# A change to a kernel

A Trainium2 kernel in Tile. Each change is traced through the code before it is run; then its result is given, and at the end why.

## The inputs

From the reference program:

~~~python
D_MODEL = 1024
BATCH = 1
SEQ = 512
DEPTH = 2
HEAD_DIM = 64
N_Q_HEADS = 8
N_KV_HEADS = 2
GQA_GROUP = N_Q_HEADS // N_KV_HEADS
ATTN_WIDTH = N_Q_HEADS * HEAD_DIM
KV_WIDTH = N_KV_HEADS * HEAD_DIM
N_CONV_GROUPS = 8
CONV_WIDTH = N_CONV_GROUPS * HEAD_DIM
MIX_WIDTH = ATTN_WIDTH + CONV_WIDTH
CONV_K = 3
WINDOW = 128
BLOCK = 128
D_FF = 2816
NORM_EPS = 1e-6
Q_END = ATTN_WIDTH
K_END = Q_END + KV_WIDTH
V_END = K_END + KV_WIDTH
CB_END = V_END + CONV_WIDTH
CC_END = CB_END + CONV_WIDTH
CH_END = CC_END + CONV_WIDTH
IN_WIDTH = CH_END
kernel_name = "hybrid_macaron_swa_shortconv"
_drawn_inputs = setup_inputs
def setup_inputs(seed: int = 0) -> dict:
    key = jax.random.key(seed)
    ks = jax.random.split(key, 20)
    f32 = jnp.float32
    def w(k, shape, fan_in):
        return jax.random.normal(k, shape, f32) * (fan_in ** -0.5)
    def gain(k, shape):
        return 1.0 + 0.05 * jax.random.normal(k, shape, f32)
    return {
        "x": jax.random.normal(ks[0], (BATCH, SEQ, D_MODEL), f32),
        "ffn1_norm": gain(ks[1], (DEPTH, D_MODEL)),
        "ffn1_wg": w(ks[2], (DEPTH, D_MODEL, D_FF), D_MODEL),
        "ffn1_wu": w(ks[3], (DEPTH, D_MODEL, D_FF), D_MODEL),
        "ffn1_wd": w(ks[4], (DEPTH, D_FF, D_MODEL), D_FF),
        "mix_norm": gain(ks[5], (DEPTH, D_MODEL)),
        "w_in": w(ks[6], (DEPTH, D_MODEL, IN_WIDTH), D_MODEL),
        "conv_w": w(ks[7], (DEPTH, CONV_K, CONV_WIDTH), CONV_K),
        "attn_sink": 0.5 * jax.random.normal(ks[8], (DEPTH, N_Q_HEADS), f32),
        "w_out": w(ks[9], (DEPTH, MIX_WIDTH, D_MODEL), MIX_WIDTH),
        "ffn2_norm": gain(ks[10], (DEPTH, D_MODEL)),
        "ffn2_wg": w(ks[11], (DEPTH, D_MODEL, D_FF), D_MODEL),
        "ffn2_wu": w(ks[12], (DEPTH, D_MODEL, D_FF), D_MODEL),
        "ffn2_wd": w(ks[13], (DEPTH, D_FF, D_MODEL), D_FF),
        "final_norm": gain(ks[14], (D_MODEL,)),
    }
def setup_inputs(seed=0):
    import zlib
    import numpy as np
    out = dict(_drawn_inputs(seed))
    spreads = {}
    factors = {'attn_sink': 5.274}
    for name, (base, spread) in spreads.items():
        noise = np.random.default_rng([zlib.crc32(name.encode()), seed]).standard_normal(out[name].shape)
        drawn = base * np.exp(spread * noise) if base else spread * noise
        out[name] = __import__('jax').numpy.asarray(drawn.astype(out[name].dtype))
    for name, factor in factors.items():
        out[name] = (out[name] * factor).astype(out[name].dtype)
    return out
~~~

## The kernel

This version passes the check below. Parts that the changes do not touch are left out, as marked.

~~~python
from contextlib import ExitStack, nullcontext
import concourse.bass as bass
import concourse.tile as tile
from concourse import mybir
from concourse.masks import make_identity
from concourse._compat import with_exitstack
F32 = mybir.dt.float32
F32R = mybir.dt.float32r
BF16 = mybir.dt.bfloat16
U16 = mybir.dt.uint16
I32 = mybir.dt.int32
AF = mybir.ActivationFunctionType
ALU = mybir.AluOpType
P = 128
D = 1024
S = 512
DEPTH = 2
HD = 64
NH = 8
NKV = 2
FF = 2816
KC = D // P
NT = S // P
EPS = 1e-6
FAR = -3.0e38
H = S // 2
INNER = (
    ("p", 0), ("d", (0,)), ("w", 1), ("w", 3), ("w", 5), ("w", 7), ("w", 9), ("s", 1), ("s", 5),
    ("d", (9, 10)),
)
LAST = INNER[:-2] + (("e", 5),)
FORMS = ("a11", "a12", "s2", "s3", "s1", "a22", "s4")
END_FORMS = ("a11", "s2", "s3", "s1", "a12", "a22", "s4")
END_LOADS = ("a11", "s1", "s3", "a12", "a22")
END = (
    ("x", "b11", (0, 0, 1)), ("x", "t2", (1, 0, -1)), ("y", "t3", (1, 1, 1)), ("x", "t1", (1, 1, -1)),
    ("w", "b21", (0, 0, 1)), ("y", "t4", (1, 0, 1)), ("x", "b22", (0, 1, 1)),
)
SHARES = ((0, 0, 1), (0, 0, 1), (1, 0, -1), (1, 1, 1), (1, 1, -1), (1, 0, 1), (0, 1, 1))
SENT_AT = {3: (0, 0), 4: (1, 1), 5: (1, 0)}
BACK_AT = {4: ((0, 0), (0, 1)), 5: ((1, 0),)}
FINAL_AT = {4: (), 5: (4, 5)}
STREAM_BACK_AT = {9: 0, 11: 1, 16: 2, 18: 3}
SCORES_AT = (5, 6, 7, 8, 9, 10, 12, 13)
SEND_AT = {7: 1, 9: 3, 11: 5}
TURN_AT = (6, 9, 8, 11, 10, 13, 14, 15)
VALUES_AT = (7, 10, 9, 12, 11, 14, 15, 16)
WARM = 3
XT_TAGS = ("sc", "aux", "aux", "mm", "sc", "sc", "aux", "aux")
OPEN = 3
SPLIT_AHEAD = 2
LOAD_AHEAD = 4
CHAINS = (
    ("x", "b11", True), ("w", "b21", True), ("x", "t2", False), ("y", "t3", True),
    ("x", "t1", False), ("y", "t4", False), ("x", "b22", False),
)
@with_exitstack
def trunk_kernel(
    ctx: ExitStack,
    tc: tile.TileContext,
    x: bass.AP,
    ffn1_norm: bass.AP,
    ffn1_wg: bass.AP,
    ffn1_wu: bass.AP,
    ffn1_wd: bass.AP,
    mix_norm: bass.AP,
    w_in: bass.AP,
    conv_w: bass.AP,
    attn_sink: bass.AP,
    w_out: bass.AP,
    ffn2_norm: bass.AP,
    ffn2_wg: bass.AP,
    ffn2_wu: bass.AP,
    ffn2_wd: bass.AP,
    final_norm: bass.AP,
    out: bass.AP,
):
    nc = tc.nc
    pe, act, dve = (mybir.EngineType.PE, mybir.EngineType.Activation, mybir.EngineType.DVE)
    const = ctx.enter_context(tc.tile_pool(name="const", bufs=1))
    xpool = ctx.enter_context(tc.tile_pool(name="xpool", bufs=1))
    wpool = ctx.enter_context(tc.tile_pool(name="wpool", bufs=1))
    work = ctx.enter_context(tc.tile_pool(name="work", bufs=1))
    ps = ctx.enter_context(tc.tile_pool(name="ps", bufs=1, space=bass.MemoryType.PSUM))
    def psum(tag, shape, name):
        return ps.tile(shape, F32, tag=tag, bufs={"mm": 4, "sc": 2, "aux": 2}[tag], name=name)
    def g2(name, dt=F32, shape=(P, S)):
        return work.tile(list(shape), dt, tag="g2", bufs=14, name=name)
    def g8(name, dt=F32R, shape=(P, 2, 2, S)):
        return work.tile(list(shape), dt, tag="g8", bufs=4, name=name)
    def parts_of(name):
        t = g8(name)
        return t[:, 0], t[:, 1]
    def stock(name, dt=F32, shape=(P, KC, P)):
        return wpool.tile(list(shape), dt, tag="raw", bufs=8, name=name)
    def form(name, dt=F32R, shape=(P, KC // 2, H)):
        return xpool.tile(list(shape), dt, tag="xf", bufs=14, name=name)
    def small(name, n=NT, dt=F32):
        return work.tile([P, n], dt, tag="small", bufs=16, name=name)
    def f32(ap):
        return ap.bitcast(F32)
    def words(ap):
        return ap.bitcast(U16).rearrange("p (n two) -> p two n", two=2)
    def lay_apart(src, name):
        halves = g2(f"halves_{name}", U16, (P, 2, S))
        nc.scalar.copy(halves, words(src))
        return halves
    zero = const.tile([P, S], BF16, name="zero")
    nc.vector.memset(zero, 0.0)
    idle = psum("sc", [P, S], "idle")
    def spin(n, into=idle):
        for _ in range(n):
            nc.tensor.matmul(into, zero[:, :P], zero, start=True, stop=True)
    spin(WARM)
    NROW = 16 + 2 * 16 + 24
    rows = [work.tile([n, P], F32, tag=f"rows{n}", bufs=1, name=f"rows{n}") for n in (16, NROW - 16)]
    sink = const.tile([P, DEPTH * NH], F32, name="sink")
    def load_rest():
        for i, w in enumerate((mix_norm, ffn2_norm)):
            nc.sync.dma_start(
                rows[1][16 * i : 16 * i + 16, :], w.rearrange("l (c p) -> (l c) p", p=P)
            )
        nc.sync.dma_start(rows[1][32:56, :], conv_w.rearrange("l k (c p) -> (l k c) p", p=P))
        nc.sync.dma_start(sink, attn_sink.rearrange("l h -> (l h)").partition_broadcast(P))
    ident = const.tile([P, P], F32, name="ident")
    make_identity(nc, ident)
    ones = const.tile([P, P], F32, name="ones")
    nc.gpsimd.memset(ones, 1.0)
    ones_r = const.tile([P, P], F32R, name="ones_r")
    nc.gpsimd.tensor_copy(ones_r, ones)
    par = const.tile([P, NROW], F32, name="par")
    def turn_rows(i):
        n = rows[i].shape[0]
        rp = psum("aux", [P, n], f"par_ps{i}")
        nc.tensor.transpose(rp, rows[i], ident[:n, :n])
        nc.scalar.copy(par[:, 16 * i : 16 * i + n], rp)
    def gain_of(i, c):
        at = 16 * (i % 3) + 8 * (i // 3) + c
        return par[:, at : at + 1]
    def conv_of(l, k, c):
        at = 48 + 12 * l + 4 * k + c
        return par[:, at : at + 1]
# ... lines 143 to 145 left out
    roomy = set()
    state = {"raw": 0, "split": 0, "group": 0, "late": None}
    def add_unit(*unit):
        units.append(unit)
        return len(units) - 1
    def rows_of(src, k0, kc, col, wide):
        return src[k0 * P : (k0 + kc) * P, col : col + wide].rearrange("(k p) n -> p k n", p=P)
    def load(r, n, a, b):
        src, k0, _, col, wide = units[n][0]
        nc.sync.dma_start(r[:, a:b, :], rows_of(src, k0 + a, b - a, col, wide))
    def need_raw(u):
        while state["raw"] <= min(u, len(units) - 1):
            n = state["raw"]
            _, _, kc, _, wide = units[n][0]
            name, shape = f"raw_{n}", (P, kc, wide)
            r = form(name, F32, shape) if n in roomy else stock(name, shape=shape)
            if n >= OPEN:
                load(r, n, 0, kc)
            for more in units[n][1:]:
                nc.gpsimd.dma_start(out=r, in_=rows_of(*more), accum_op=ALU.add)
            raw_of[n] = r
            state["raw"] += 1
    def split(hi, lo, raw, eng=nc.vector):
        return nc.scalar.copy(hi, raw), eng.tensor_sub(lo, raw, f32(hi))
    def split_far(hi, lo, raw):
        nc.scalar.activation(lo, raw, AF.Copy, scale=-1.0)
        nc.scalar.copy(hi, raw)
        return nc.gpsimd.dma_start(out=f32(lo), in_=raw, accum_op=ALU.add)
    def need_split(g):
        while state["split"] <= min(g, len(order) - 1):
# ... lines 176 to 204 left out
            hi = wpool.tile(shape, F32R, tag="wh", bufs=3, name=f"wh_{n}")
            lo = wpool.tile(shape, F32R, tag="wl", bufs=3, name=f"wl_{n}")
# ... lines 207 to 230 left out
    def take_split(ahead=SPLIT_AHEAD):
        n = state["group"]
        state["group"] += 1
        need_split(n + ahead)
        return n, *split_of.pop(n)
    def group(rhs, between=None, own=None, order=range(KC), tag="mm"):
        n, hi, lo = own or take_split()
        acc = psum(tag, [P, S], f"acc_{n}")
        order = order[: len(rhs)]
        first, last = order[0], order[-1]
        late = n == OPEN
# ... lines 242 to 252 left out
    def abreast(kc):
        return max(1, KC // kc) if kc in (2, 4) else 1
    def level(n, hi, lo, rhs, wide):
        accs = [psum("mm", [P, S], f"acc_{n}_{j}") for j in range(wide)]
        cols = [slice(j * P, (j + 1) * P) for j in range(wide)]
        for k, (xh, xl) in enumerate(rhs):
            for j in range(wide):
                nc.tensor.matmul(accs[j], hi[:, k, cols[j]], xh, start=k == 0, stop=False)
                nc.tensor.matmul(accs[j], lo[:, k, cols[j]], xh, start=False, stop=False)
            for j in range(wide):
                nc.tensor.matmul(
                    accs[j], hi[:, k, cols[j]], xl, start=False, stop=k + 1 == len(rhs)
                )
        return accs
    def halves_of(n, wide, last):
        blocks = list(range(0, n, wide))
        return blocks[len(blocks) // 2 :] + blocks[: len(blocks) // 2] if last else blocks
    def down(rhs, fresh=False, last=False):
        wide = abreast(len(rhs))
        for c in halves_of(KC, wide, last):
            n, hi, lo = take_split()
            if fresh and c == 0:
                yield from enumerate(level(n, hi, lo, rhs, wide))
                continue
            for j in range(wide):
                cols = slice(j * P, (j + 1) * P)
                own = (f"{n}_{j}", hi[:, :, cols], lo[:, :, cols])
                tag = ("sc", "sc", "aux", "aux")[j] if fresh else "mm"
                yield c + j, group(rhs, own=own, tag=tag)
    def plan():
        def cols(src, k0, kc, n, how=None, last=False):
            wide = abreast(kc)
            for b in halves_of(n, wide, last):
                order.append((add_unit((src, k0, kc, b * P, wide * P)), how))
        def plain(wg, wu, b):
            for w in (wg, wu):
                for j in range(2):
                    order.append((add_unit((w, 0, KC, (2 * b + j) * P, P)), None))
        def seven(at, how):
            u = len(units)
            for what in (((0, 0),), ((1, 0), (1, 1)), ((0, 1),), ((1, 0), (0, 0)), ((1, 1),)):
                for h in range(2):
                    add_unit(*(at(o, j, h) for o, j in what))
            order.extend((u, (what, h, how(what, h))) for what in FORMS for h in range(2))
# ... lines 297 to 336 left out
    MIX_COLS = (2, 0, 1, 5, 7, 3, 6, 8, 4)
    plan()
    xpair = [xpool.tile([P, 2, S], F32, tag=f"x{c}", name=f"x{c}") for c in range(KC // 2)]
    xs = [xpair[c // 2][:, c % 2, :] for c in range(KC)]
    eps = const.tile([P, 1], F32, name="eps")
    nc.gpsimd.memset(eps, EPS)
    def newton(out, guess, mean):
        nc.vector.tensor_mul(out, guess, guess)
        nc.vector.scalar_tensor_tensor(mean, mean, -0.5, out, op0=ALU.mult, op1=ALU.mult)
        nc.vector.scalar_tensor_tensor(out, mean, 1.5, guess, op0=ALU.add, op1=ALU.mult)
    class Norm:
        def __init__(self, i):
            self.i = i
            self.h = [None] * KC
            self.acc = None
            self.inv = None
            self.full = []
            self.seven = Seven(self.full, room_g8, f"{i}")
            self.make, self.forms = self.seven.make, self.seven.forms
            self.pairs = {}
            self.begun = set()
            self.order = range(KC)
        def take(self, c, src=None):
            xc = xs[c] if src is None else src
            g = gain_of(self.i, c)
            if c % 2 == 0:
                self.pair = [form(f"x{n}_{self.i}_{c}", shape=(P, 2, S)) for n in "hl"]
            hi, lo = (t[:, c % 2, :] for t in self.pair)
            self.h[c] = (hi, lo)
            nc.scalar.activation(hi, xc, AF.Copy, scale=g)
            nc.vector.scalar_tensor_tensor(lo, xc, g, f32(hi), op0=ALU.mult, op1=ALU.subtract)
        def square(self, c):
            if self.acc is None:
                self.acc = work.tile([P, S], F32, tag="nacc", bufs=1, name=f"nacc_{self.i}")
                nc.scalar.activation(self.acc, xs[c], AF.Square)
                return
            sq = work.tile([P, S], F32, tag="nsq", bufs=2, name=f"nsq_{self.i}_{c}")
            nc.scalar.activation(sq, xs[c], AF.Square)
            nc.vector.tensor_add(self.acc, self.acc, sq)
        def take_half(self, o, t):
# ... lines 377 to 390 left out
            if self.acc is None:
                self.acc = work.tile([P, S], F32, tag="nacc", bufs=1, name=f"nacc_{self.i}")
            acc = self.acc[:, at]
            for m in range(2 * o, 2 * o + 2):
                sq = work.tile([P, 2, H], F32, tag="nsq", bufs=2, name=f"nsq_{self.i}_{m}_{t}")
# ... lines 396 to 402 left out
        def parts(self):
            hi, lo = g2(f"sqh_{self.i}", F32R), g2(f"sql_{self.i}", F32R)
            split(hi, lo, self.acc)
            return hi, lo
        def groups(self, n, accs=()):
            accs = list(accs) or [group(self.h, order=self.order)]
            parts = None if self.inv else self.parts()
            while len(accs) < n:
                due = parts and len(accs) == 1
                accs.append(
                    group(self.h, lambda k, hi, lo: due and k == 2 and self.factors(parts))
                )
            return accs
        def factors(self, parts):
# ... lines 417 to 420 left out
            self.inv = work.tile([P, S], F32, tag="inv", bufs=2, name=f"inv_{i}")
# ... lines 422 to 427 left out
            newton(self.inv, r, v)
        def scale(self, halves=(0, 1)):
            for half in halves:
                self.full.append(g8(f"hf_{self.i}_{half}", F32, (P, KC // 2, S)))
                for c in range(4 * half, 4 * half + 4):
                    nc.vector.scalar_tensor_tensor(
                        self.full[half][:, c % 4, :],
                        xs[c],
                        gain_of(self.i, c),
                        self.inv,
                        op0=ALU.mult,
                        op1=ALU.mult,
                    )
    class Seven:
        def __init__(self, full, room, name, far=()):
            self.full, self.room, self.name, self.forms = full, room, name, {}
            self.far = far
# ... lines 445 to 487 left out
    def room_g8(name):
        t = g8(f"sums_{name}", F32, (P, 2, KC // 2, H))
        return t[:, 0], t[:, 1]
    def room_form(name):
        return [form(f"sum{n}_{name}", F32) for n in range(2)]
# ... lines 493 to 497 left out
    xin = [xin[n // 2][:, n % 2] for n in range(4)]
    def load_x(tp, c0, n, queue=nc.sync):
        half, j = divmod(c0, NT)
        queue.dma_start(
            xin[2 * half + tp][:, :, j * P : (j + n) * P],
            x[0, 2 * tp * P : 2 * (tp + 1) * P, c0 * P : (c0 + n) * P].rearrange(
                "(t p) d -> p t d", p=P
            ),
        )
# ... lines 507 to 526 left out
    tps = [None] * KC
    def turn_x(c):
        half, j = divmod(c, NT)
        tps[c] = psum(XT_TAGS[c], [P, S], f"xt_{c}")
        for t in range(NT):
            nc.tensor.transpose(
                tps[c][:, t * P : (t + 1) * P],
                xin[2 * half + t // 2][:, t % 2, j * P : (j + 1) * P],
                ident,
            )
    def copy_x(c, eng=nc.vector):
        (eng.copy if eng is nc.scalar else eng.tensor_copy)(xs[c], tps[c])
    def squares(n):
        for t in range(2):
            at = n // 2 * NT + n % 2 * 2 + t
            nc.scalar.activation(
                g2(f"xsq_{n}_{t}"), xin[n][:, t, :], AF.Square, accum_out=s8[:, at : at + 1]
            )
    first = [
        tuple(wpool.tile([P, KC, P], F32R, tag=f"w{p}", bufs=3, name=f"w{p}_{n}") for p in "hl")
# ... lines 547 to 549 left out
    def own(n, a, b):
        hi, lo = first[n]
        split(hi[:, a:b, :], lo[:, a:b, :], (r0, r1, r2)[n][:, a:b, :])
# ... lines 553 to 636 left out
    bias_f = const.tile([P, NH * P], F32, name="bias")
    bias = bias_f.bitcast(BF16).rearrange("p (h k) -> p h k", h=NH)
    def bias_steps():
        made = {}
        def masks():
            di = g2("dist_i", I32, (P, 2 * P))
            nc.gpsimd.iota(di, pattern=[[-1, 2 * P]], base=P, channel_multiplier=1)
            df = work.tile([P, 2 * P], F32, tag="nsq", bufs=2, name="dist")
            nc.vector.tensor_copy(df, di)
            m0 = work.tile([P, 2 * P], F32, tag="nsq", bufs=2, name="mask0")
            m1 = g2("mask1", F32, (P, 2 * P))
            nc.vector.tensor_scalar(m0, df, 0.0, FAR, op0=ALU.is_lt, op1=ALU.mult)
            nc.vector.tensor_scalar(m1, df, float(P), FAR, op0=ALU.is_ge, op1=ALU.mult)
            nc.vector.tensor_add(m0, m0, m1)
            made["m"] = df, m0
        def heads(*hs):
            df, m0 = made["m"]
            for h in hs:
                nc.vector.scalar_tensor_tensor(
                    bias[:, h, :], df, -(2.0 ** -(h + 1)), m0, op0=ALU.mult, op1=ALU.add
                )
        def step(n):
            with tc.issue_after(state["rest"]):
                if n == 0:
                    masks()
                else:
                    heads(*((0, 1), (2, 3), (4,), (5,), (6,), (7,))[n - 1])
# ... lines 664 to 677 left out
    def stream(accs, wh, wl, xh, xl, h, start):
        for u in range(2):
            tok = slice(u * P, (u + 1) * P)
            for k in range(2):
                for i, (x_, w) in enumerate(((xh, wh), (xl, wh), (xh, wl))):
# ... lines 683 to 689 left out
                    )
    def share(ops, by, between, y=None, soon=None, behind=(), still=None, on=None):
        accs = dict(on or {})
        for step, (acc, operand, start) in enumerate(CHAINS):
# ... lines 694 to 729 left out
    class Apart:
        def __init__(self, name):
            self.name, self.y = name, {}
            self.sent = {}
        def add(self, t, o, acc, by):
            if (t, o) not in self.y:
                self.y[t, o] = g2(f"apart{t}_{o}_{self.name}")
                nc.scalar.activation(self.y[t, o], acc, AF.Copy, scale=by)
                return
            part = self.y[t, o]
            nc.vector.scalar_tensor_tensor(part, acc, by, part, op0=ALU.mult, op1=ALU.add)
        def send(self, o, t):
            to = self.sent[o, t] = g8(f"turned_{self.name}_{o}_{t}", U16, (P, 2, NT, H))
            for u in range(2):
                halves = lay_apart(self.y[2 * t + u, o], f"{self.name}_{o}_{2 * t + u}")
                nc.sync.dma_start_transpose(
                    to.rearrange("p a c s -> p (a c) s")[:, :, u * P : (u + 1) * P],
                    halves.rearrange("p a n -> p (a n)"),
                )
        def back(self, o, t):
            for m in range(2 * o, 2 * o + 2):
                part = xpair[m][:, :, t * H : (t + 1) * H]
                if (o, t) in self.sent:
                    whole = g2(f"back_{self.name}_{m}_{t}")
                    j = 2 * (m - 2 * o)
                    with tc.issue_after(state["cast"]):
                        nc.scalar.copy(
                            words(whole).rearrange("p two (c s) -> p two c s", c=2),
                            self.sent[o, t][:, :, j : j + 2, :],
                        )
                    nc.vector.tensor_add(part, part, whole.rearrange("p (c s) -> p c s", c=2))
                    continue
                tp = psum("sc", [P, 2, H], f"back_{self.name}_{m}_{t}")
                for j in range(2):
                    c = (2 * m + j) % NT
                    for u in range(2):
                        nc.tensor.transpose(
                            tp[:, j, u * P : (u + 1) * P],
                            self.y[2 * t + u, o][:, c * P : (c + 1) * P],
                            ident,
                        )
                nc.vector.tensor_add(part, part, tp)
    def ahead(ops, at):
        return lambda step: ops.make(*at.get(step, ()))
    def ffn(norm, stages, after=None, late=None):
        acts = {}
        def plain(b):
            gates = []
            def gate(acc):
                t = g2(f"gate_{norm.i}_{b}_{len(gates)}")
                nc.vector.tensor_mul(t, acc, norm.inv)
                nc.scalar.activation(t, t, AF.Silu)
                nc.vector.tensor_mul(t, t, norm.inv)
                gates.append(t)
            hi, lo = parts_of(f"a_{norm.i}_{b}")
            def up(j, acc):
                t = gates[j]
                nc.vector.tensor_mul(t, acc, t)
                split(hi[:, j, :], lo[:, j, :], t)
# ... lines 789 to 805 left out
            acts[b] = (hi, lo)
        def winograd2(b, between=None):
            name = f"{norm.i}_{b}"
            accs = {}
# ... lines 810 to 812 left out
            def keep(what, u, src):
                kept[what, u] = g2(f"{what}_{name}_{u}")
                nc.scalar.copy(kept[what, u], src)
            for step, (acc, operand, start) in enumerate(CHAINS):
# ... lines 817 to 848 left out
                if step < 3:
                    norm.make(CHAINS[step + 4][1])
                if between:
                    between(step)
            if b in blocks:
                crossing.append(Crossing(b, name, ups, {0: (0, 1), 1: (2, 3)}))
            if b in blocks:
                return
            if b in tails:
                crossing.append(Tail(b, name, ups))
                return
            if b in few:
                raws[b] = [form(f"raw_a{n}_{name}", F32, (P, 2, S)) for n in range(2)]
            def turn(c, tag="sc"):
                tp = psum(tag, [P, S], f"at_{name}_{c}")
                for t in range(NT):
                    nc.tensor.transpose(
                        tp[:, t * P : (t + 1) * P], ups[t][:, c * P : (c + 1) * P], ident
                    )
                if b in few:
                    nc.scalar.copy(raws[b][c // 2][:, c % 2, :], tp)
                    return
                if b + c // 2 not in acts:
                    acts[b + c // 2] = [form(f"a{n}_{name}_{c}", shape=(P, 2, S)) for n in "hl"]
                hi, lo = acts[b + c // 2]
                split(hi[:, c % 2, :], lo[:, c % 2, :], tp)
            pending.extend(lambda *tag, c=c: turn(c, *tag) for c in range(NT))
        class Crossing:
            def __init__(self, b, name, ups, due):
                self.b, self.name, self.ups, self.due = b, name, ups, due
                self.steps = 0
                self.to = None
            def send(self, t):
                if self.to is None:
                    self.to = g8(f"turned_{self.name}", U16, (P, 2, NT, S))
                halves = lay_apart(self.ups[t], f"{self.name}_{t}")
                nc.sync.dma_start_transpose(
                    self.to.rearrange("p a c s -> p (a c) s")[:, :, t * P : (t + 1) * P],
                    halves.rearrange("p a n -> p (a n)"),
                )
            def step(self):
                n = self.steps
                self.steps += 1
                for t in self.due.get(n, ()):
                    self.send(t)
                at = n - 5
                if at in (0, 1) and self.b != max(blocks):
                    self.join(*((0, 1), (2, 3))[at])
                    return at == 1
                return False
            def join(self, *cs):
                if self.b not in raws:
                    raws[self.b] = g8(f"raw_a_{self.name}", F32, (P, KC // 2, S))
                with tc.issue_after(state["cast"]):
                    for c in cs:
                        nc.scalar.copy(words(raws[self.b][:, c, :]), self.to[:, :, c, :])
            def join_half(self, t):
                if self.b not in raws:
                    raws[self.b] = g8(f"raw_a_{self.name}", F32, (P, KC // 2, S))
                at = slice(t * H, (t + 1) * H)
                with tc.issue_after(state["cast"]):
                    for c in (0, 2):
                        whole = raws[self.b][:, c : c + 2, :].rearrange("p c s -> p (c s)")
                        nc.scalar.copy(
                            words(whole).rearrange("p two (c s) -> p two c s", c=2)[:, :, :, at],
                            self.to[:, :, c : c + 2, at],
                        )
        class Tail:
            def __init__(self, b, name, ups):
                self.b, self.name, self.ups = b, name, ups
            def step(self):
                return False
            def during(self, n):
                if n == 1:
                    self.to = [form(f"turned{h}_{self.name}", U16, (P, NT, S)) for h in range(2)]
                for t in {1: (0, 1), 2: (2, 3)}.get(n, ()):
                    halves = lay_apart(self.ups[t], f"{self.name}_{t}")
                    for h in range(2):
                        nc.sync.dma_start_transpose(
                            self.to[h][:, :, t * P : (t + 1) * P], halves[:, h, :]
                        )
                if n == 5:
                    self.whole = g8(f"raw_a_{self.name}", F32, (P, 2, 2, S))
                    self.rejoin(0)
            def rejoin(self, j):
                whole = self.whole[:, j].rearrange("p c s -> p (c s)")
                with tc.issue_after(state["cast"]):
                    for h in range(2):
                        nc.scalar.copy(
                            words(whole)[:, h, :],
                            self.to[h][:, 2 * j : 2 * (j + 1), :].rearrange("p c s -> p (c s)"),
                        )
            def parts(self, j):
                hi, lo = acts[self.b + j] = [form(f"a{n}_{self.name}_{j}", shape=(P, 2, S)) for n in "hl"]
                split(hi, lo, self.whole[:, j])
        def shared(b):
            return Seven(lambda: [raws[b], raws[b + 2]], room_form, f"s_{norm.i}_{b}")
        def joined(between):
            def step(n):
                if n == 3:
                    crossing[0].join_half(0)
                if n == 4:
                    crossing.pop(0).join_half(1)
                if crossing and isinstance(crossing[-1], Tail):
                    crossing[-1].during(n)
                between(n)
            return step
        def turns(step):
            if step < 2:
                flush()
            if step == 2:
                flush(2, "mm")
            crossing[:] = [c for c in crossing if not c.step()]
        crossing = []
        sevens = [b for what, b in stages if what == "s"]
        blocks = [b + j for what, b in stages if what in "se" for j in (0, 2)]
        few = [b + 4 for what, b in stages if what == "e"]
        tails = [b[0] for what, b in stages if what == "d" and len(b) == 2]
        raws = {}
        pending = []
        def flush(n=1, *tag):
            for _ in range(n):
                if pending:
                    pending.pop(0)(*tag)
        end = None
        kept = {}
        apart = Apart(f"{norm.i}")
        for i, (what, b) in enumerate(stages):
            if what == "w" and stages[i + 1][0] == "s":
                ops = shared(sevens[0])
                winograd2(b, ahead(ops, {3: ("b11",), 4: ("b21",), 5: ("t2",), 6: ("t3",)}))
            elif what == "w":
                if after is None and b == 1:
                    end = apart = Finale()
                between = late if b == 5 else end.step if end else None
                winograd2(b, between)
            if what == "s" and end:
                ends = [
                    Seven(full, None, f"e_{n}")
                    for n, full in enumerate((lambda b=b: [raws[b + 4], raws[b + 6]], raws[b + 8]))
                ]
                def between(step):
                    if 0 < step < 3:
                        flush(2, "mm")
                    for at, n, operand in ((3, 0, "b11"), (4, 1, "b11"), (5, 0, "t2"), (6, 1, "t2")):
                        if step == at:
                            ends[n].make(operand)
                share(ops, 0.5, joined(between), apart, still=kept)
            elif what == "e":
                end.last(ends, kept)
                return
            elif what == "s" and b == sevens[0]:
                then = shared(sevens[1])
                share(
                    ops,
                    0.5,
                    joined(ahead(then, {3: ("b11",), 4: ("b21",), 5: ("t2",), 6: ("t3",)})),
                    apart,
                    still=kept,
                )
            elif what == "s":
                def between(step):
                    if step == 1:
                        crossing[0].rejoin(1)
                    if step in (4, 5):
                        with tc.issue_after(state["rest"]):
                            crossing[0].parts(step - 4)
                    if step in SENT_AT:
                        apart.send(*SENT_AT[step])
                    if step == 6:
                        apart.back(1, 1)
                share(then, 0.5, between, apart, behind=(0, 2, 3), on=kept)
            if what == "p":
                plain(b)
                if late:
                    turn_rows(1)
            if what != "d":
                continue
            rhs = [(acts[k][0][:, j, :], acts[k][1][:, j, :]) for k in b if k in acts for j in range(2)]
            final = i + 1 == len(stages)
            if final:
                after.norm.order = halves_of(KC, 1, True)
            for c, acc in down(rhs, b == (0,), final):
                if b == (0,):
                    made = {0: "b21", 2: "t2", 5: "t3"}
                    if c in made:
                        norm.make(made[c])
                if b == (0,) and norm.i == 0:
                    part = g2(f"down_{c}")
                    nc.scalar.activation(part, acc, AF.Copy, scale=0.5)
                    nc.gpsimd.dma_start(out=xs[c], in_=part, accum_op=ALU.add)
                else:
                    nc.vector.scalar_tensor_tensor(
                        xs[c], acc, 0.5, xs[c], op0=ALU.mult, op1=ALU.add
                    )
                flush()
                if final:
                    for quarter in BACK_AT.get(c, ()):
                        apart.back(*quarter)
                    for k in FINAL_AT.get(c, (c,)):
                        after(k)
    class Finale:
        def __init__(self):
            self.y, self.steps = [], 0
            self.to = None
            self.gain = []
        def step(self, step):
            n = self.steps
            self.steps += 1
            if n < NT:
                self.send(n)
            tps = []
            for t, tag in {0: ((0, "sc"), (1, "sc")), 2: ((2, "aux"), (3, "aux"))}.get(n, ()):
                tp = psum(tag, [P, S], f"yt_{t}")
                for j in range(NT):
                    nc.tensor.transpose(
                        tp[:, j * P : (j + 1) * P], xs[j][:, t * P : (t + 1) * P], ident
                    )
                tps.append(tp)
            if n == 0:
                self.y.append([bias_f[:, half * S : (half + 1) * S] for half in range(2)])
                self.y.append([g2(f"ytok1_{half}") for half in range(2)])
                for t in range(2):
                    nc.scalar.copy(self.y[t][0], tps[t])
            if n == 2:
                self.late = tps
            if n == 3:
                for t in (2, 3):
                    room = xpool.tile([P, 2, S], F32, tag=f"x{t}", name=f"ytok{t}")
                    self.y.append([room[:, half, :] for half in range(2)])
                    nc.scalar.copy(self.y[t][0], self.late[t - 2])
            if n in STREAM_BACK_AT:
                t = STREAM_BACK_AT[n]
                with tc.issue_after(state["cast"]):
                    nc.scalar.copy(words(self.y[t][1]), self.to[:, :, t, :])
        def send(self, j):
            if j == 0:
                self.to = g8("turned_x", U16, (P, 2, NT, S))
            halves = lay_apart(xs[NT + j], f"x_{j}")
            nc.sync.dma_start_transpose(
                self.to.rearrange("p a t s -> p (a t) s")[:, :, j * P : (j + 1) * P],
                halves.rearrange("p a n -> p (a n)"),
            )
        def add(self, t, o, acc, by):
            part = self.y[t][o]
            nc.vector.scalar_tensor_tensor(part, acc, by, part, op0=ALU.mult, op1=ALU.add)
        def close(self, acc, t, half, by, ssq, c0=0):
            wide = acc.shape[1]
            y = self.y[t][half][:, c0 : c0 + wide]
            nc.vector.scalar_tensor_tensor(y, acc, by, y, op0=ALU.mult, op1=ALU.add)
            sq = work.tile([P, S], F32, tag="nsq", bufs=2, name=f"ysq_{half}_{t}_{c0}")
            nc.scalar.activation(sq[:, :wide], y, AF.Square, accum_out=ssq)
        def guess(self, t, ssq, rest):
            r = small(f"r_end{t}", 1)
            nc.scalar.activation(r, ssq, AF.Abs_reciprocal_sqrt, scale=1.0 / D, bias=rest)
            return r
        def mend(self, t, ssq, rest, r):
            v, y = (small(f"{n}_end{t}", 1) for n in "vy")
            nc.vector.scalar_tensor_tensor(v, ssq, 1.0 / D, rest, op0=ALU.mult, op1=ALU.add)
            newton(y, r, v)
            return y
        def root(self, t, ssq, rest):
            return self.mend(t, ssq, rest, self.guess(t, ssq, rest))
        def last(self, ops, accs):
            for half in range(2):
                gb = g2(f"gain_{half}")
                nc.sync.dma_start(
                    gb, final_norm[half * S : (half + 1) * S].partition_broadcast(P)
                )
                self.gain.append(gb)
            done = small("done", NT)
            def first(acc, t, half, by):
                rest = done[:, t : t + 1]
                self.close(acc, t, half, by, rest)
                y = self.y[t][half]
                nc.gpsimd.tensor_mul(y, y, self.gain[half])
                nc.vector.tensor_scalar(rest, rest, 1.0 / D, EPS, op0=ALU.mult, op1=ALU.add)
            def piece(acc, t, half, by, c0=0):
                ssq = small(f"ssq_end{t}_{c0}", 1)
                self.close(acc, t, half, by, ssq, c0)
                return ssq
            def scale(t, by, late):
                h = late if t < NT // 2 else 1 - late
                y = self.y[t][h]
                if late:
                    nc.vector.scalar_tensor_tensor(
                        y, y, by, self.gain[h], op0=ALU.mult, op1=ALU.mult
                    )
                else:
                    nc.scalar.activation(y, y, AF.Copy, scale=by)
                cols = slice(h * S, (h + 1) * S)
                queue = nc.scalar if not late and t == NT - 1 else nc.sync
                queue.dma_start(out[0, t * P : (t + 1) * P, cols], y)
            for step, (acc, operand, (o, half, sign)) in enumerate(END):
                by = 0.5 * sign
                for op in ops:
# ... lines 1145 to 1148 left out
                if start:
                    tag = {"x": "mm", "y": "sc", "w": "aux"}[acc]
                    accs[acc] = [psum(tag, [P, S], f"{acc}_e_{u}") for u in range(2)]
                for n, op in enumerate(ops):
                    xh, xl = op.forms[operand]
# ... lines 1154 to 1157 left out
                for u in range(2):
                    t = 2 * half + u
                    if step < 3:
                        self.add(t, o, accs[acc][u], by)
                    elif step < 5:
                        first(accs[acc][u], t, o, by)
                    if step == 3 and u == 1:
                        self.add(t, 0, accs[acc][u], 0.5)
                    if step == 5:
                        ssq = piece(accs[acc][u], t, o, by)
                        by_t = self.root(t, ssq, done[:, t : t + 1])
                        for late in (1, 0):
                            scale(t, by_t, late)
            weights = []
            for op in ops:
# ... lines 1173 to 1178 left out
            def products(into, u, c0, wide, start):
                tok, cols = slice(u * P, (u + 1) * P), slice(c0, c0 + wide)
                for i, (xh, xl, wh, wl) in enumerate(weights):
                    for j, (x_, w) in enumerate(((xh, wh), (xl, wh), (xh, wl))):
                        nc.tensor.matmul(
                            into,
                            x_[:, tok],
                            w[:, cols],
                            start=start and i + j == 0,
# ... lines 1188 to 1191 left out
            a, b = NT - 2, NT - 1
            with tc.manual_schedule(engines={act, dve}):
                ssq = piece(products(accs["x"][0], 0, 0, S, False), a, 0, 0.5)
                early = self.guess(a, ssq, done[:, a : a + 1])
                by = self.mend(a, ssq, done[:, a : a + 1], early)
                for late in (0, 1):
                    scale(a, by, late)
                one = piece(products(psum("mm", [P, H], "z_0"), 1, 0, H, True), b, 0, 0.5)
                rest = done[:, b : b + 1]
                nc.vector.scalar_tensor_tensor(
                    rest, one, 1.0 / D, rest, op0=ALU.mult, op1=ALU.add
                )
                two = piece(products(psum("mm", [P, H], "z_1"), 1, H, H, True), b, 0, 0.5, H)
                by = self.mend(b, two, rest, self.guess(b, two, rest))
                for late in (1, 0):
                    scale(b, by, late)
    def mix(l, norm, after):
        q = [None] * NH
        mixed = [g8(f"m_{l}_{j}", F32, (P, KC // 2, S)) for j in range(2)]
        ops = Seven(mixed, room_g8, f"m_{l}", far=("t1", "t4", "b22"))
        def scaled(acc, name, by=None):
            t = g2(name)
            if by is None:
                nc.vector.tensor_mul(t, acc, norm.inv)
            else:
                nc.vector.scalar_tensor_tensor(t, acc, by, norm.inv, op0=ALU.mult, op1=ALU.mult)
            return t
# ... lines 1219 to 1228 left out
        def take_values():
            vf = scaled(vacc, f"vf_{l}")
            vp = psum("aux", [P, NT, NKV, HD], f"vp_{l}")
            for t in range(NT):
                nc.tensor.transpose(
                    vp[:, t].rearrange("p g d -> p (g d)"), vf[:, t * P : (t + 1) * P], ident
                )
            vv = stock(f"vv_{l}", F32R, (P, NT * NKV, 2, HD))
            vsrc = vp.rearrange("p t g d -> p (t g) d")
            nc.scalar.copy(vv[:, :, 0, :], vsrc)
            nc.vector.tensor_sub(vv[:, :, 1, :], vsrc, f32(vv[:, :, 0, :]))
            return vv
        class Unit:
            def __init__(self, n, g):
                self.n, self.g = n, g
                self.name = f"{l}_{n}_{g}"
                self.lo = 0 if n else P
            def scores(self):
# ... lines 1247 to 1283 left out
                for h in range(4):
                    p = self.p[:, h, lo:]
                    nc.vector.tensor_scalar(p, p, sums[:, h : h + 1], None, op0=ALU.mult)
            def send(self):
                self.room = crossing[:, todo.index(self) // 2 % 2, :]
                halves = self.room.bitcast(U16).rearrange("p (two n) -> p two n", two=2)
                nc.scalar.copy(halves, words(self.p.rearrange("p h k -> p (h k)")))
                self.turned = self.p.rearrange("p h k -> p (h k)").bitcast(U16)
                nc.sync.dma_start_transpose(
                    self.turned.rearrange("p (c q) -> p c q", q=P),
                    halves.rearrange("p two n -> p (two n)"),
                )
            def join(self, kb):
                whole = self.room[:, kb * 4 * P : (kb + 1) * 4 * P]
                with tc.issue_after(state["cast"]):
                    nc.scalar.copy(
                        words(whole).rearrange("p two (h q) -> p two h q", h=4),
                        self.turned.rearrange("p (two h k q) -> p k two h q", two=2, h=4, q=P)[:, kb],
                    )
                return whole.rearrange("p (h q) -> p h q", h=4)
# ... lines 1304 to 1338 left out
        def attend(step):
            done = None
            if step in SEND_AT:
                todo[SEND_AT[step]].send()
            for at, stage in ((VALUES_AT, "values"), (TURN_AT, "turn"), (SCORES_AT, "scores")):
                if step in at:
                    done = getattr(todo[at.index(step)], stage)() or done
            return done
# ... lines 1347 to 1361 left out
        step = 6
        def product():
            return group(norm.h, own=take_split(SPLIT_AHEAD - 1))
        def go_on():
            nonlocal step
            last = attend(step)
            if step == TURN_AT[-1]:
                state["turned"] = last.ins
            step += 1
            with tc.issue_after(last.ins) if last else nullcontext():
                need_split(state["group"] - 1 + SPLIT_AHEAD + (step >= TURN_AT[-1]))
# ... lines 1373 to 1403 left out
        share(ops, 1.0, after.step, soon={(0, 1): ("t2",), (1, 0): ("t1",), (1, 1): ("t3",), (2, 0): ("t4",)})
        state["late"] = None
    class into:
        def __init__(self, norm):
            self.norm = norm
        def __call__(self, c):
            self.norm.take(c)
            self.norm.square(c)
        def step(self, step):
            part = {3: (0, 0), 4: (1, 1), 5: (1, 0), 6: (0, 1)}.get(step)
            if part:
                self.norm.take_half(*part)
# ... lines 1416 to 1424 left out
_INS = [
# ... lines 1426 to 1428 left out
_OUTS = [((1, 512, 1024), "float32")]
def kernel(**inputs):
# ... lines 1431 to 1437 left out
    for name in _INS:
        a = _np.ascontiguousarray(inputs[name])
        arrays[f"in_{name}_dram"] = a
        args.append(nc.dram_tensor(f"in_{name}_dram", a.shape, _mybir.dt.from_np(a.dtype), kind="ExternalInput").ap())
    for i, (shape, dtype) in enumerate(_OUTS):
        dt = _mybir.dt.from_np(_np.dtype(dtype))
        args.append(nc.dram_tensor(f"out_{i}_dram", shape, dt, kind="ExternalOutput").ap())
# ... lines 1445 to 1449 left out
~~~

## The check

Each version is built for the chip and then run in the instruction-level simulator with its race detector on. The run must end, and the outputs must be finite and agree with the reference within bounds. A version can fail by a data race, a semaphore race, a deadlock, NaN or inf, wrong values, a read of memory that it has not written, or a refusal by the build. The simulator fills memory that was never written with NaN and refuses most reads of bytes that still belong to an earlier tile. Tile gives a tile its slot at its first write; tiles of one tag take their slots in the order in which the code first writes them, while other ready work may be reordered; a deadlock over slots is found when the kernel is built. The race detector takes semaphore waits and drains, with what follows from them, as order. Queue order serves between TensorE's matmuls and transposes, except in the row-tile case below; on another engine it does not order a compute instruction's write after an earlier compute instruction's read, whatever the distance. It also counts as data races, when nothing orders them, two engines on one PSUM bank and 32-partition quadrant, reads included; two matmuls from different row tiles of one tiling mode into one bank and quadrant; and two Pool instructions in which different Q7 cores both read or both write the same 16 partitions, the cores being counted from each operand's start partition. A wait on an engine's compute instruction covers its earlier compute instructions. Most reads of SBUF or PSUM bytes last written under another tensor's name are refused, padding included.

## Change 1, to the kernel above

~~~diff
--- before.py
+++ after.py
@@ -40,7 +40,10 @@
 SENT_AT = {3: (0, 0), 4: (1, 1), 5: (1, 0)}
 BACK_AT = {4: ((0, 0), (0, 1)), 5: ((1, 0),)}
 FINAL_AT = {4: (), 5: (4, 5)}
-STREAM_BACK_AT = {9: 0, 11: 1, 16: 2, 18: 3}
+STREAM_SENT_AT = {0: (4, 5), 1: (6, 7), 3: (0, 1), 4: (2, 3)}
+STREAM_BACK_AT = {
+    9: (0, 1), 10: (1, 1), 11: (2, 1), 16: (3, 1), 17: (0, 0), 18: (1, 0), 23: (2, 0), 24: (3, 0),
+}
 SCORES_AT = (5, 6, 7, 8, 9, 10, 12, 13)
 SEND_AT = {7: 1, 9: 3, 11: 5}
 TURN_AT = (6, 9, 8, 11, 10, 13, 14, 15)
@@ -980,7 +983,7 @@
             elif what == "w":
                 if after is None and b == 1:
                     end = apart = Finale()
-                between = late if b == 5 else end.step if end else None
+                between = late if late and b == 5 else end.step if end else None
                 winograd2(b, between)
             if what == "s" and end:
                 ends = [
@@ -1049,46 +1052,37 @@
                         after(k)
     class Finale:
         def __init__(self):
-            self.y, self.steps = [], 0
-            self.to = None
+            self.y, self.steps = [None] * NT, 0
+            self.to = [None] * 2
             self.gain = []
         def step(self, step):
             n = self.steps
             self.steps += 1
-            if n < NT:
-                self.send(n)
-            tps = []
-            for t, tag in {0: ((0, "sc"), (1, "sc")), 2: ((2, "aux"), (3, "aux"))}.get(n, ()):
-                tp = psum(tag, [P, S], f"yt_{t}")
-                for j in range(NT):
-                    nc.tensor.transpose(
-                        tp[:, j * P : (j + 1) * P], xs[j][:, t * P : (t + 1) * P], ident
-                    )
-                tps.append(tp)
-            if n == 0:
-                self.y.append([bias_f[:, half * S : (half + 1) * S] for half in range(2)])
-                self.y.append([g2(f"ytok1_{half}") for half in range(2)])
-                for t in range(2):
-                    nc.scalar.copy(self.y[t][0], tps[t])
-            if n == 2:
-                self.late = tps
-            if n == 3:
-                for t in (2, 3):
-                    room = xpool.tile([P, 2, S], F32, tag=f"x{t}", name=f"ytok{t}")
-                    self.y.append([room[:, half, :] for half in range(2)])
-                    nc.scalar.copy(self.y[t][0], self.late[t - 2])
+            for c in STREAM_SENT_AT.get(n, ()):
+                self.send(c)
             if n in STREAM_BACK_AT:
-                t = STREAM_BACK_AT[n]
-                with tc.issue_after(state["cast"]):
-                    nc.scalar.copy(words(self.y[t][1]), self.to[:, :, t, :])
-        def send(self, j):
+                self.back(*STREAM_BACK_AT[n])
+        def send(self, c):
+            half, j = divmod(c, NT)
             if j == 0:
-                self.to = g8("turned_x", U16, (P, 2, NT, S))
-            halves = lay_apart(xs[NT + j], f"x_{j}")
+                self.to[half] = g8(f"turned_x_{half}", U16, (P, 2, NT, S))
+            halves = lay_apart(xs[c], f"x_{c}")
             nc.sync.dma_start_transpose(
-                self.to.rearrange("p a t s -> p (a t) s")[:, :, j * P : (j + 1) * P],
+                self.to[half].rearrange("p a t s -> p (a t) s")[:, :, j * P : (j + 1) * P],
                 halves.rearrange("p a n -> p (a n)"),
             )
+        def back(self, t, half):
+            if self.y[t] is None:
+                if t == 0:
+                    rooms = [bias_f[:, h * S : (h + 1) * S] for h in range(2)]
+                elif t == 1:
+                    rooms = [g2(f"ytok{t}_{h}") for h in range(2)]
+                else:
+                    room = xpool.tile([P, 2, S], F32, tag=f"x{t}", name=f"ytok{t}")
+                    rooms = [room[:, h, :] for h in range(2)]
+                self.y[t] = rooms
+            with tc.issue_after(state["cast"]):
+                nc.scalar.copy(words(self.y[t][half]), self.to[half][:, :, t, :])
         def add(self, t, o, acc, by):
             part = self.y[t][o]
             nc.vector.scalar_tensor_tensor(part, acc, by, part, op0=ALU.mult, op1=ALU.add)
~~~

### Trace

1. The hunks, in order.
 - Constants: `STREAM_SENT_AT` is new. `STREAM_BACK_AT` now maps a step to a `(t, half)` pair, eight entries from 9 to 24.
 - `ffn`: `between` for `b == 5` falls through to `end.step` when `late` is empty.
 - `Finale.__init__`: `self.y` becomes four `None`s, `self.to` two.
 - `Finale.step`: the PE transposes into "sc" and "aux" PSUM and their scalar copies go. `send(c)` runs on all eight chunks.
 - `send`: two g8 tiles `turned_x_0` and `turned_x_1`, and eight `halves_x_c` in g2.
 - `back`: creates the rooms lazily (`bias_f`, two g2, tags x2 and x3) and copies U16 words on ScalarE.

2. How many steps does `Finale.step` get? `LAST` is `INNER[:-2] + (("e", 5),)`: p0, d(0), w1, w3, w5, w7, w9, s1, e5. `w9` is followed by "s", so it takes the `ahead(...)` branch. Before, `b == 5` got `late`, hence 7 × 3 = 21 steps (0 to 20) if `late` is empty in the last ffn. Now w1 is 0–6, w3 7–13, w5 14–20, w7 21–27. The highest key is 24, so every entry is reached if `between` runs once per step. `if between: between(step)` stands in the printed part of the loop.

3. Does the new conditional disturb another ffn? It parses as `late if (late and b == 5) else (end.step if end else None)`. `end` is set only when `after is None and b == 1`. Elsewhere `end` is `None`, and the value is `late` or `None` as before. The call that supplies `late` is not printed; with `late` given in the last ffn the old form would have been taken, and step 14 would then fall in w7. The steps would then end at 20, and entries 23 and 24 would be missed. The printed use `if late: turn_rows(1)` in "p" turns `rows[1]`, the parameters needed by the first mix, which places `late` in the first ffn.

4. Coverage of chunks and pieces. Sent: n=0 gives 4, 5; n=1 gives 6, 7; n=3 gives 0, 1; n=4 gives 2, 3. `divmod(4, 4)` is (1, 0), so `self.to[1]` is made before 5, 6 and 7 use it; chunk 0 makes `self.to[0]`. Back: (0..3, 1) at 9, 10, 11, 16 and (0..3, 0) at 17, 18, 23, 24. All eight pieces appear once, each after all four sends of its half.

5. Shapes and values. `halves` is [P, 2, 512] U16, flattened to 1024. The output view is [P, 8, 128] at columns `j * P`. Block a·4+t at partition p' receives word a of token t·128+p', for feature j·128+p. So `to[half][:, :, t, :]` is [P, 2, 512], word first, matching `words(self.y[t][half])`. Joined, that is exactly x for features half·512 onward, which is what `add` expects at `self.y[t][o]`. A 16-bit integer through ScalarE's fp32 path is exact. The DMA transpose carries a 2-byte dtype from SP into SBUF, which the Trainium skill allows.

6. Two transposing streams? The Trainium skill says transposes on different descriptor streams corrupt each other. Every transpose here, x and `Crossing` alike, is `nc.sync.dma_start_transpose`: one stream.

7. The g8 tag, 4 slots, is the tight place. `blocks` is 1, 3, 5, 7; each Crossing takes T (turned) at its step 0 in the next w; all but block 7's take R (raw_a) at their step 5 and read T last at step 6.
 - n=0: X1 is first written. Others possible: hf0, hf1 and sums, with plain's `a` tile read out in the preceding down. That is the same demand as the old `turned_x`.
 - n=3: X0 needs a slot. `norm.make(CHAINS[step + 4][1])` runs at steps 0, 1, 2, the last being b22, ahead of `between(3)`. With b11 and down's b21, t2, t3, all seven operands are made. Readers of hf and sums therefore precede X0 in code, as far as the partly unseen `make` shows.
 - n=7: X1, X0, T1. n=12: adds R1, four. n=13: T1's last read.
 - n=14: X1, X0, R1, T3, four. n=16: X1's last read. n=19: R3 gives X0, R1, T3, R3, four. n=20: T3 ends.
 - n=21: X0, R1, R3, T5, four. n=24: X0's last read. n=26: R5 gives R1, R3, T5, R5.
 - w9: T7 replaces T5.
 Never five, and each release's last reader comes before the claiming first write in code. The dates in the tables (16 before 19, 24 before 26) close the deadlock suspicion.

8. g2, 14 slots. Formerly `ytok1_0` was claimed at n=0 and `ytok1_1` at n=11; now `ytok1_1` at n=10 and `ytok1_0` at n=18, since a slot is given at first write. Transient halves now come two at a time, while at n=0 to 4 the persistent ytok tile is gone. Each half is freed by its own DMA, which for chunks 0 and 1 waits only on X0's slot, released by earlier code. The total with unseen tiles cannot be formed.

9. Tags x2 and x3, one slot each. `ytok2` is first written at n=11, `ytok3` at n=16. The previous owner, `xpair[2]`, holds xs[4] and xs[5], last read by `lay_apart` at n=0; `xpair[3]` holds xs[6], xs[7], last read at n=1. Could `send(0..3)` read a replaced tile? Those are xpair[0] and [1], whose tags are not reused. Tile's slot release puts the write behind the reads.

10. `bias_f` is written from n=9; its attention readers belong to a finished mix, and Tile tracks write-after-read on that const tile. Are all rooms filled before `Finale.add`? It runs in the share after w9 and reads RAW-tracked tiles; half 0's last piece is n=24, in w7. Neither U16 word is left out: `p two n` covers both.

11. Removed code: the PE transposes, their "sc"/"aux" tiles and `self.late`. No other printed line names `late` on the object or `yt_`. Tile builds the waits for the accesses it tracks, so none vanishes by hand. PSUM claims only shrink, and no new PSUM access appears.

12. `issue_after(state["cast"])` adds a same-engine edge to an instruction already traced, so it points backward.

13. Weighing: no fault was found. The riskiest new access is `turned_x_0` in g8 while `turned_x_1`, T1 and R1 are alive; `STREAM_BACK_AT` 16 and 24 against the joins at 19 and 26 close it. What remains open is the unseen part of `make` and `winograd2`. The forecast is a pass.

Verdict before the run: it passes the check (chance of passing: 85 in 100).

### Result

The version passed the check. It also gave the right result on a Trainium2 chip.

## Why change 1 passed

A near version read memory that it had not written, or went out of bounds:

~~~text
RuntimeError: Attempt to read data for sbuf tensor ytok2_12417 (id: 2110) accessed memory that's potentially conflicting with
  - x2_91 (line 342, id: 16)
~~~

From that version to this one:

~~~diff
--- before.py
+++ after.py
@@ -984,5 +984,5 @@
                 if after is None and b == 1:
                     end = apart = Finale()
-                between = late if b == 5 else end.step if end else None
+                between = late if late and b == 5 else end.step if end else None
                 winograd2(b, between)
             if what == "s" and end:
~~~

The place most easily broken is the number of times `Finale.step` runs. In `LAST` the units w1, w3, w5 and w7 could each give seven calls; w9 takes the `ahead(...)` branch. `STREAM_BACK_AT` now has keys up to 24, so it needs at least 25 calls, 0 to 24, of the 28 that the four units can give; three units give only 21. In the near version `late if b == 5` wins even when `late` is empty, so w5 makes no call. Only w1, w3 and w7 step, and the count ends at 20. Keys 23 and 24, which hold `(2, 0)` and `(3, 0)`, are then never met.

Half 0 of `ytok2` is thus never written, although half 1 was written at step 11. `ytok2` takes the slot of tag x2, so those bytes still belong to `x2`. The message names exactly `ytok2` against `x2`. The reader is likely `Finale.add`, through `part = self.y[t][o]`, since the message prints no instruction for the read. The rule, taken from the check and the message, is that most reads of bytes of an earlier tile are refused.

`late if late and b == 5` lets w5 fall through to `end.step`, so steps 23 and 24 fall in w7 and precede the share. The kernel before change 1 was protected by its last key, 18, which lies within 20.

The trace in hindsight. The forecast was right. Steps 2 and 3 decided it: they count 21 calls under the old condition and 28 under the new one, and name entries 23 and 24 as the ones that would be missed. The near version's run confirms that for `(2, 0)`.



Step 13 ranked the g8 slots as the riskiest access; the near run points instead to the step count, which step 2 had closed. Step 3 inferred from `turn_rows(1)` that `late` is empty in the last ffn, since the call is left out; the pass agrees with that. Steps 7 and 8 rested partly on unseen parts of `make` and `winograd2` and on a g2 total that could not be formed; the pass settles that the build found slots.

To carry over. When a change extends a table keyed by a running step count, count the calls the stage list and its conditions really give, and check that every key whose entry fills part of a reused tile is met before the first read of that part.
